# A change to a kernel

A Trainium2 kernel in Tile. Each change is traced through the code before it is run; then its result is given, and at the end why.

## The inputs

From the reference program:

~~~python
D_MODEL = 1024
BATCH = 1
SEQ = 256
DEPTH = 1
CTX_LEN = 256
GRID_W = 64
N_MIXERS = 2
EPS = 1e-6
N_MOD = 6
HG_EXPAND = 128
HG_HEADS = D_MODEL // HG_EXPAND
HG_DV = D_MODEL // HG_HEADS
HG_CHUNK = 64
N_HG_PROJ = 5
POOL_WINDOWS = (2, 4, 8, 16)
POOL_GROUPS = len(POOL_WINDOWS)
POOL_GDIM = D_MODEL // POOL_GROUPS
N_EXPERTS = 16
N_EXPERT_GROUPS = 4
EXPERTS_PER_GROUP = N_EXPERTS // N_EXPERT_GROUPS
TOP_K = 2
D_EXPERT = 256
DEPTH_2 = 4
CHUNK = 64
N_MIXERS_2 = 3
N_RET = (DEPTH_2 + 2) // 3
N_CONV = (DEPTH_2 + 1) // 3
N_SB = DEPTH_2 // 3
RET_HEADS = 4
RET_DK = D_MODEL // RET_HEADS
RET_DV = 2 * D_MODEL // RET_HEADS
ROPE_BASE = 10000.0
CONV_WIDTH = 31
SB_HEADS = 16
SB_DH = D_MODEL // SB_HEADS
SB_BLOCK = 128
D_FF = 4 * D_MODEL
_drawn_inputs = setup_inputs
def setup_inputs(seed=0):
    out = dict(first_inputs(seed))
    for name, value in second_inputs(seed + 1).items():
        if name != "x":
            out[name + "_2"] = value
    return out
def setup_inputs(seed=0):
    import zlib
    import numpy as np
    out = dict(_drawn_inputs(seed))
    spreads = {}
    factors = {'ctx': 3.501,
     'c_ctx': 4.236,
     'hg_lb_fwd': 2.786,
     'hg_lb_bwd': 2.729,
     'ret_q_norm_2': 3.88,
     'ret_k_norm_2': 3.925,
     'ret_gn_w_2': 4.004,
     'ret_gn_b_2': 7.964,
     'conv_pw1_b_2': 8.0,
     'conv_dw_b_2': 5.817,
     'conv_ln_w_2': 5.491,
     'conv_ln_b_2': 8.0,
     'conv_pw2_b_2': 7.091,
     'sb_q_norm_2': 8.0,
     'sb_k_norm_2': 26.847,
     'final_norm_2': 8.208}
    for name, (base, spread) in spreads.items():
        noise = np.random.default_rng([zlib.crc32(name.encode()), seed]).standard_normal(out[name].shape)
        drawn = base * np.exp(spread * noise) if base else spread * noise
        out[name] = __import__('jax').numpy.asarray(drawn.astype(out[name].dtype))
    for name, factor in factors.items():
        out[name] = (out[name] * factor).astype(out[name].dtype)
    return out
~~~

## The kernel

This version passes the check below. Parts that the changes do not touch are left out, as marked.

~~~python
import math
from contextlib import ExitStack, nullcontext
import numpy as np
import concourse.bass as bass
from concourse import mybir
from concourse.masks import make_identity
F32 = mybir.dt.float32
F32R = mybir.dt.float32r
BF16 = mybir.dt.bfloat16
I32 = mybir.dt.int32
AF = mybir.ActivationFunctionType
OP = mybir.AluOpType
AX = mybir.AxisListType
D = 1024
T = 256
EPS = 1e-6
NEXP = 16
# ... lines 18 to 23 stand in the diff
    def __init__(self, tc, a, ctx, dump=None):
# ... lines 25 to 35 stand in the diff
        self.n = 0
        self.traced = 0
        self.loaded = 0
        self.used = 0
        self.raw = {}
        self.spl = {}
        self.nchunks = a["w"].shape[0]
# ... lines 43 to 45 left out
    def t8(self, shape, dt=F32):
        return self.p8.tile(shape, dt, tag="t8", name=self.nm("t8"))
    def t4(self, shape, dt=F32):
        return self.p4.tile(shape, dt, tag="t4", name=self.nm("t4"))
    def t2(self, shape, dt=F32):
        return self.p2.tile(shape, dt, tag="t2", name=self.nm("t2"))
    def tiny(self, shape, dt=F32):
        return self.pt.tile(shape, dt, tag="tiny", name=self.nm("tiny"))
    def psum(self, shape):
# ... lines 55 to 67 stand in the diff
        lo = self.wp.tile([128, 1024], F32R, tag="lo", name=f"wlo_{i}")
        self.nc.scalar.activation(hi, r, AF.Copy)
        self.nc.vector.tensor_sub(lo, r, hi.bitcast(F32))
# ... lines 71 to 77 stand in the diff
        return [t.rearrange("p (k c) -> p k c", c=cols) for t in c]
    def mm_a(self, out, w, x, ks=range(8)):
        nc = self.nc
        wh, wl = w
        for i, (ww, j) in enumerate(((wh, 0), (wl, 0), (wh, 1))):
            for k in ks:
                nc.tensor.matmul(out, ww[:, k], x[j][:, k], start=(i == 0 and k == 0), stop=(i == 2 and k == 7))
    def mm_b(self, out, w, x, tok, k0, nk, first, last):
        nc = self.nc
        wh, wl = w
        for i, (ww, j) in enumerate(((wh, 0), (wl, 0), (wh, 1))):
            for k in range(nk):
                nc.tensor.matmul(out, x[j][:, k0 + k, tok], ww[:, k], start=(first and i == 0 and k == 0),
                                 stop=(last and i == 2 and k == nk - 1))
    def tok(self, tt):
        return slice(tt * 128, (tt + 1) * 128)
# ... lines 94 to 99 left out
    def step(self):
        for g in list(self.side):
            if next(g, StopIteration) is StopIteration:
                self.side.remove(g)
    def flush(self):
        while self.side:
            self.step()
# ... lines 107 to 112 left out
    def proj_tok(self, xs, evac, pt=None):
# ... lines 114 to 120 left out
    def proj_feat(self, x):
        p = self.psum([128, 2, 256])
        for mt in range(2):
            self.mm_a(p[:, mt], self.chunk(128), x)
        return p
    def new_acc(self):
        return [[self.psum([128, 512]) for _ in range(2)] for _ in range(2)]
    def out_chunks(self, srcs, acc, first=True, last=True, hold=0, done=None, step=(), tmajor=False):
        n = len(srcs)
        ws = []
        for c in range(n):
            ws.append(self.chunk(1024))
            if c < n - hold:
                for tt in range(2):
                    for half in range(2):
                        self.out_mm(acc, ws[c], srcs[c], tt, half, first and c == 0, last and c == n - 1)
            if c in step:
                self.step()
        order = [(tt, half) for tt in range(2) for half in range(2)]
        for tt, half in order if tmajor else sorted(order, key=lambda o: o[1]):
            for c in range(n - hold, n):
                self.out_mm(acc, ws[c], srcs[c], tt, half, first and c == 0, last and c == n - 1)
            if done is not None:
                with self.tc.high_priority(400):
                    done(tt, half)
# ... lines 146 to 148 left out
    def hilo(self, src, shape=None, hi=None, lo=None):
        hi_ = hi if hi is not None else self.t8(shape, F32R)
        lo_ = lo if lo is not None else self.t8(shape, F32R)
        self.nc.scalar.activation(hi_, src, AF.Copy)
        self.nc.vector.tensor_sub(lo_, src, hi_.bitcast(F32))
        return hi_, lo_
    def consts(self):
        nc, a, cp = self.nc, self.a, self.cp
        def c(name, shape, dt=F32):
            return cp.tile(shape, dt, tag=name, name=name)
        self.ident = c("ident", [128, 128])
# ... lines 160 to 163 left out
        nc.vector.memset(self.epsc, EPS)
        self.ones_q = c("ones_q", [128, 128])
        nc.vector.memset(self.ones_q, 1.0 / 256)
        self.ones_d = c("ones_d", [128, 128])
        nc.vector.memset(self.ones_d, 1.0 / 1024)
# ... lines 169 to 185 stand in the diff
    def bcast_row(self, i):
        t = self.t4([128, 1024])
        self.nc.gpsimd.dma_start(t, self.a["rows"][i:i + 1].partition_broadcast(128).rearrange("p a d -> p (a d)"))
        return t
    def rpow(self, e):
        r = self.tiny([128, e.shape[1]])
        self.nc.gpsimd.tensor_tensor(r, e, self.mhalf[:, :e.shape[1]], op=OP.pow)
        return r
# ... lines 194 to 202 stand in the diff
        e = self.tiny([128, 1])
        nc.vector.tensor_scalar(e, ms[:, 0:1], ms[:, 1:2], EPS, op0=OP.add, op1=OP.add)
        return e
    def norm_rstd(self, src):
        return self.rpow(self.mean_sq(src))
    def transposes(self, src, k0, n=4):
        pt = self.psum([128, n, 128])
        for k in range(n):
            self.nc.tensor.transpose(pt[:, k], src[:, (k0 + k) * 128:(k0 + k + 1) * 128], self.ident)
        return pt
    def mods(self):
        g = self.mods_gen()
        while True:
            try:
                next(g)
            except StopIteration as e:
                return e.value
# ... lines 220 to 246 left out
        pt = self.psum([128, 4, 2])
# ... lines 248 to 253 left out
    def mod_bcast(self, r, dst, brow, h):
        nc = self.nc
        s = slice(h * 512, (h + 1) * 512)
        if h == 0:
            nc.gpsimd.dma_start(dst, self.a["rows"][brow:brow + 1].partition_broadcast(128).rearrange("p a d -> p (a d)"))
        p = self.psum([128, 512])
        nc.tensor.matmul(p, self.sel4, r, start=True, stop=True)
        nc.vector.tensor_add(dst[:, s], p, dst[:, s])
    def later(self, fn, lag=1):
        def g():
            for _ in range(lag):
                yield
            fn()
        self.side.append(g())
    def first_mods(self):
        nc, cp = self.nc, self.cp
        cc = self.cc
        sg = self.tiny([128, 8, 2])
# ... lines 272 to 277 left out
    def norm_t(self, src_tile):
        nc = self.nc
        xt = self.t8([128, 8, 256])
        for tt in range(2):
            s = src_tile[:, tt]
            xs = self.t4([128, 1024])
            r = self.norm_rstd(s)
            nc.vector.tensor_scalar(xs, s, r[:, 0:1], None, op0=OP.mult)
            for h in range(2):
                pt = self.transposes(xs, 4 * h)
                nc.scalar.activation(xt[:, 4 * h:4 * h + 4, self.tok(tt)], pt, AF.Copy)
        return xt
    def modulate(self, xt, A, B, i, hl, half):
        nc = self.nc
        hi, lo = hl
# ... lines 293 to 297 left out
    def block_one(self):
        nc, cp = self.nc, self.cp
        self.first_mods()
        B1 = cp.tile([128, 8, 2], F32, tag="B1", name="B1")
        A1 = cp.tile([128, 8, 2], F32, tag="A1", name="A1")
        bm = self.col("bmod")
        ctx = self.t8([128, 2, 1024])
        nc.sync.dma_start(ctx, self.a["ctx"].rearrange("(t p) d -> p t d", p=128))
# ... lines 306 to 312 stand in the diff
        hc, hl = ([self.t8([128, 8, 256], F32R) for _ in range(2)] for _ in range(2))
        pt = [self.psum([128, 512]) for _ in range(4)]
        for h in range(2):
            r = self.mods()
            self.mod_cols(r, B1, bm[:, 0:8], h)
# ... lines 318 to 336 left out
    def hgrn(self, hc, hl):
        nc, cp = self.nc, self.cp
        lb = cp.tile([128, 2, 8], F32, tag="lb", name="lb")
        oml = cp.tile([128, 2, 8], F32, tag="oml", name="oml")
        lgt = self.col("lb").rearrange("p (d s h) -> p d s h", d=2, s=2)
        df = self.tiny([128, 2, 8])
# ... lines 343 to 352 stand in the diff
        vl = self.t8([128, 2, 1024])
        for cb in range(2):
            cs = slice(cb * 512, (cb + 1) * 512)
            def ev(i, tt, p):
                if i == 0:
                    nc.scalar.activation(vc[:, tt, cs], p, AF.Copy)
                else:
                    nc.vector.tensor_copy(vl[:, tt, cs], p)
            self.proj_tok([hc, hl], ev, None if cb else self.vpt)
        gs = {}
        def gproj(pr):
# ... lines 364 to 370 stand in the diff
        yl = self.t8([128, 8, 256], F32R)
        self.A2 = cp.tile([128, 8, 2], F32, tag="A2", name="A2")
        self.B2 = cp.tile([128, 8, 2], F32, tag="B2", name="B2")
        g1 = self.t4([128, 1024])
        bm = self.col("bmod")
        def a2(r, h):
            self.mod_cols(r, self.A2, bm[:, 32:40], h)
            self.mod_scale(self.A2, self.col("norm2"), h)
# ... lines 379 to 386 left out
        for pr in range(4):
            if pr:
                gproj(pr - 1)
            self.hgrn_pair(pr, hc, hl, vc, vl, gs, yh, yl, lb, oml, smask, ones)
        assert next(self.modg, None) is None
        r = self.mods()
        self.later(lambda r=r: a2(r, 0))
# ... lines 394 to 430 stand in the diff
        gate = lambda: self.after(self.last_exp) if pr else nullcontext()
        pq = self.proj_feat(hl)
        q = self.t2([128, 2, 256])
        with gate():
            nc.scalar.activation(q, pq, AF.Sigmoid)
# ... lines 436 to 438 left out
        for d in range(2):
            f = self.t4([128, 2, 2, 256])
            kk = self.t4([128, 2, 2, 256])
# ... lines 442 to 459 left out
    def hgrn_prep(self, d, q, f, kk, smask, ones):
# ... lines 461 to 463 left out
        cum = self.t2([128, 2, 256])
        cf = cum.rearrange("p a b -> p (a b)")
        ll = f[:, 1].rearrange("p m t -> p (m t)")
        for i in range(2):
# ... lines 468 to 476 stand in the diff
            nc.vector.memset(kc[:, :, 255:256], 1.0)
        else:
            nc.scalar.activation(kc[:, :, 1:256], R[:, :, 0:255], AF.Exp)
            nc.vector.memset(kc[:, :, 0:1], 1.0)
        nc.gpsimd.tensor_mul(kc, kc, kk[:, 0])
        c3 = cf.rearrange("p (c b) -> p c b", b=64)
# ... lines 483 to 492 left out
        nc.scalar.activation(ak, ak, AF.Exp, scale=-1.0)
# ... lines 494 to 500 left out
        kt = d4.rearrange("p (a c) b -> p a (c b)", a=2)
        nc.vector.tensor_mul(kt, kt, k3)
        return kc, aq, ak, cum, kt, el
    def hgrn_side(self, pr, heads, q, dirs, vc, vl, gs, yh, yl, smask, ones):
# ... lines 505 to 511 left out
        for tt in range(2):
# ... lines 513 to 535 left out
        S = {}
# ... lines 537 to 575 left out
        for tt in range(2):
# ... lines 577 to 583 left out
        nc.scalar.activation(sq, pof, AF.Square, scale=1.0 / math.sqrt(128.0))
        e = self.tiny([128, 4])
        nc.vector.tensor_reduce(e, sq, axis=AX.X, op=OP.add)
        nc.vector.tensor_scalar(e, e, EPS, None, op0=OP.add)
        r = self.rpow(e)
        nc.vector.tensor_mul(sq, pof, r.unsqueeze(2).to_broadcast([128, 4, 128]))
        yield
        pt = self.psum([128, 2, 256])
        for i in range(2):
            for tt in range(2):
# ... lines 594 to 689 stand in the diff
        v.tensor_tensor(w8[:, 3], s4[:, :, 2], s4[:, :, 3], op=OP.min)
        v.tensor_max(w8[:, 4], w8[:, 0], w8[:, 2])
        v.tensor_tensor(w8[:, 5], w8[:, 0], w8[:, 2], op=OP.min)
        v.tensor_max(w8[:, 6], w8[:, 1], w8[:, 3])
        v.tensor_max(w8[:, 6], w8[:, 5], w8[:, 6])
        v.tensor_add(w8[:, 7], w8[:, 4], w8[:, 6])
        g3 = w8[:, 7].rearrange("p (t g) -> p t g", g=4)
        bm = self.tiny([128, 2, 1])
        v.tensor_reduce(bm.rearrange("p t a -> p (t a)"), g3, axis=AX.X, op=OP.max)
        oh = self.tiny([128, 2, 4])
        v.tensor_tensor(oh, g3, bm.to_broadcast([128, 2, 4]), op=OP.is_equal)
        np_ = self.tiny([128, 2, 4])
        v.tensor_scalar(np_, oh, -1.0, 1.0, op0=OP.mult, op1=OP.add)
# ... lines 703 to 709 stand in the diff
            if i < 3:
                v.tensor_tensor(cn[:, i, :, i + 1:4], si.to_broadcast([128, 8, 3 - i]), s4[:, :, i + 1:4], op=OP.is_ge)
            if i > 0:
                v.tensor_tensor(cn[:, i, :, 0:i], si.to_broadcast([128, 8, i]), s4[:, :, 0:i], op=OP.is_gt)
        v.tensor_add(cn[:, 0:2], cn[:, 0:2], cn[:, 2:4])
        v.tensor_add(cn[:, 0], cn[:, 0], cn[:, 1])
# ... lines 716 to 765 stand in the diff
        wB = self.bcast_row(ROW[rowname])
        hn = (self.t8([128, 8, 256], F32R), self.t8([128, 8, 256], F32R))
        en = []
        ms = [self.tiny([128, 2]) for _ in range(2)]
        def done(tt, h):
            xt = self.x[:, tt]
            self.residual(acc, tt, h, scale)
            self.feat(tt, h, wB, hn)
            self.sq_half(xt, ms[tt], h)
            if h == 1:
                e = self.ecol()
                self.nc.vector.tensor_scalar(e, ms[tt][:, 0:1], ms[tt][:, 1:2], EPS, op0=OP.add, op1=OP.add)
                en.append(e)
        return (hn, en), done
    def residual(self, acc, tt, h, scale):
        s = slice(h * 512, (h + 1) * 512)
        xt = self.x[:, tt, s]
# ... lines 783 to 786 left out
    def last(self, acc, rowname, scale):
        nc = self.nc
        wB = self.bcast_row(ROW[rowname])
        def done(tt, h):
            self.residual(acc, tt, h, scale)
            if h == 0:
                return
            xt = self.x[:, tt]
            r = self.norm_rstd(xt)
            for h in range(2):
                s = slice(h * 512, (h + 1) * 512)
                o = self.t2([128, 512])
                nc.vector.scalar_tensor_tensor(o, xt[:, s], r[:, 0:1], wB[:, s], op0=OP.mult, op1=OP.mult)
                nc.sync.dma_start(self.a["out"][tt * 128:(tt + 1) * 128, s], o)
# ... lines 801 to 803 left out
        hn, en = hin
        r2 = []
        for tt in range(2):
# ... lines 807 to 809 left out
        acc = None
        pend = []
# ... lines 812 to 839 left out
        ws = [self.chunk(128) for _ in range(4)]
        for ks in (range(0, 4), range(4, 8)):
# ... lines 842 to 846 left out
        for tt in range(2):
# ... lines 848 to 854 left out
        for tt in range(2):
# ... lines 856 to 877 left out
        A = self.t2([128, 2, 256])
        B = self.t2([128, 2, 256])
# ... lines 880 to 884 left out
        pr = self.psum([128, 256])
# ... lines 886 to 890 left out
        nc.scalar.activation(rs, rs, AF.Exp, scale=-0.5)
# ... lines 892 to 909 left out
        py = [self.psum([128, 512]) for _ in range(2)]
# ... lines 911 to 914 left out
        for tt in range(2):
# ... lines 916 to 936 left out
        hn, en = hin
        rc = self.rcols(en)
        v = [self.t8([128, 2, 1024]) for _ in range(2)]
        for cb in range(4):
# ... lines 941 to 957 left out
        uh = [self.t8([128, 8, 256], F32R) for _ in range(2)]
        ul = [self.t8([128, 8, 256], F32R) for _ in range(2)]
# ... lines 960 to 967 left out
        pend = []
# ... lines 969 to 978 left out
        acc = self.new_acc()
        nxt, done = self.boundary(acc, rowname)
        srcs = [((uh[k // 8], ul[k // 8]), k % 8) for k in range(16)]
        self.out_chunks(srcs, acc, hold=4, done=done)
# ... lines 983 to 998 left out
        hn, en = hin
        rc = self.rcols(en)
# ... lines 1001 to 1033 left out
        pm = self.psum([128, 256])
# ... lines 1035 to 1049 left out
        nc.scalar.activation(rs, rs, AF.Exp, scale=-0.5)
# ... lines 1051 to 1055 left out
        ah = self.t8([128, 8, 256], F32R)
        al = self.t8([128, 8, 256], F32R)
# ... lines 1058 to 1061 left out
        acc = self.new_acc()
        pb = self.bcast_row(ROW["pw2b"])
        for tt in range(2):
            nc.gpsimd.tensor_add(self.x[:, tt], self.x[:, tt], pb)
        nxt, done = self.boundary(acc, rowname)
        self.out_chunks([((ah, al), k) for k in range(8)], acc, hold=4, done=done)
# ... lines 1068 to 1073 left out
        pr = self.psum([128, 2, 256])
# ... lines 1075 to 1078 left out
        nc.scalar.activation(rs, rs, AF.Exp, scale=-0.5)
# ... lines 1080 to 1088 left out
        py = None
# ... lines 1090 to 1123 left out
        self.hilo(py, hi=yh[:, s], lo=yl[:, s])
    def sb(self, hin, rowname):
        nc = self.nc
        hn, en = hin
        rc = self.rcols(en)
        v = self.t8([128, 2, 1024])
        for cb in range(2):
# ... lines 1131 to 1147 left out
        acc = self.new_acc()
        nxt, done = self.boundary(acc, rowname)
        self.out_chunks([((yh, yl), k) for k in range(8)], acc, hold=4, done=done)
        return nxt
    def run(self):
# ... lines 1153 to 1157 left out
        hn = (self.hn, self.en)
        d = self.dump or (lambda *_: None)
        hn = self.retention(hn, 0, "ffn0")
        hn = self.ffn(hn, "mix1")
        d(2, self.x)
        hn = self.conv(hn, "ffn1")
        d(3, self.x)
        hn = self.ffn(hn, "mix2")
        hn = self.sb(hn, "ffn2")
        d(4, self.x)
        hn = self.ffn(hn, "mix3")
        hn = self.retention(hn, 1, "ffn3")
# ... lines 1170 to 1180 left out
def _pack_a(w):
    c = w.shape[1]
    return w.reshape(8, 128, c // 128, 128).transpose(2, 1, 0, 3).reshape(c // 128, 128, 1024)
def _pack_b(w):
    k, c = w.shape
    return w.reshape(k // 256, 2, 128, c // 512, 512).transpose(3, 0, 2, 1, 4).reshape(-1, 128, 1024)
def _pack_o(w):
    return w.reshape(-1, 128, 1024)
def _stream(i):
# ... lines 1190 to 1194 left out
    for p in range(4):
        if p:
            out.append(gq[2 * p - 2:2 * p])
        out.append(q[2 * p:2 * p + 2])
        out += [zf[2 * p:2 * p + 2], zb[2 * p:2 * p + 2]]
    out.append(gq[6:])
# ... lines 1201 to 1210 stand in the diff
        q, k, g = _pack_a(w[:, 0:D]), _pack_a(w[:, D:2 * D]), _pack_a(w[:, 4 * D:])
        for h in range(RH):
            out.extend([q[2 * h:2 * h + 2], k[2 * h:2 * h + 2]])
        out.append(g)
        out.append(_pack_o(i["ret_w_out_2"][j]))
# ... lines 1216 to 1238 left out
    return np.ascontiguousarray(np.concatenate(out, axis=0))
# ... lines 1240 to 1256 left out
    return np.ascontiguousarray(np.concatenate([parts[n] for n in COLS], axis=1))
def _tables():
    f = np.float32
    half = 128
    inv = np.power(f(10000.0), -np.arange(half, dtype=f) / f(half)).astype(f)
    ang = (np.arange(T, dtype=f)[:, None] * inv[None, :]).astype(f)
    trig = np.stack([np.cos(ang).T, np.sin(ang).T], axis=1).astype(f)
    lg = np.log(1.0 - np.exp2(-5.0 - np.arange(RH)))
# ... lines 1265 to 1267 left out
    dec = np.where(vis[None], np.exp(lg[:, None, None] * np.abs(t - s)[None]), 0.0)
    decay = np.concatenate([dec[:, 0:128, :], dec[:, 128:, 128:]], axis=2).transpose(1, 0, 2).astype(f)
    tri = np.zeros((128, 192), np.int32)
    r = np.arange(128)
    for b in range(2):
        tri[64 * b:64 * b + 64, 64 * b:64 * b + 64] = np.triu(np.ones((64, 64)))
# ... lines 1274 to 1287 stand in the diff
    out["wm"] = np.ascontiguousarray(i["w_mod"][0].reshape(2, 4, 128, 12, 512).transpose(3, 0, 2, 1, 4)[[0, 2, 1, 3] + list(range(4, 12))]
                                     .reshape(24, 128, 2048))
    out["colv"] = _cols(i)
    out["x"] = np.ascontiguousarray(i["x"][0])
    out["ctx"] = np.ascontiguousarray(i["ctx"][0])
    out["cc"] = np.ascontiguousarray(np.stack([i["c"][0], i["c_ctx"]]).reshape(2, 8, 128).transpose(2, 1, 0))
# ... lines 1294 to 1319 left out
~~~

## The check

Each version is built for the chip and then run in the instruction-level simulator with its race detector on. The run must end, and the outputs must be finite and agree with the reference within bounds. A version can fail by a data race, a semaphore race, a deadlock, NaN or inf, wrong values, a read of memory that it has not written, or a refusal by the build. The simulator fills memory that was never written with NaN and refuses most reads of bytes that still belong to an earlier tile. Tile gives a tile its slot at its first write; tiles of one tag take their slots in the order in which the code first writes them, while other ready work may be reordered; a deadlock over slots is found when the kernel is built.

## Change 1, to the kernel above

~~~diff
--- before.py
+++ after.py
@@ -18,6 +18,8 @@
 RH = 4
 SBH = 16
 TAPS = 31
+NRAW = 5
+NSPL = 4
 PAD = TAPS - 1
 BIG = 1e30
 class Build:
@@ -25,11 +27,11 @@
         self.tc, self.nc, self.a, self.dump = tc, tc.nc, a, dump
         pool = lambda **k: ctx.enter_context(tc.tile_pool(**k))
         self.cp = pool(name="cp", bufs=1)
-        self.wp = pool(name="wp", bufs=5)
+        self.wp = pool(name="wp", bufs=NSPL)
         self.p8 = pool(name="p8", bufs=9)
         self.p4 = pool(name="p4", bufs=5)
         self.p2 = pool(name="p2", bufs=16)
-        self.pt = pool(name="pt", bufs=12)
+        self.pt = pool(name="pt", bufs=16)
         self.pe = pool(name="pe", bufs=8)
         self.ps = pool(name="ps", bufs=8, space=bass.MemoryType.PSUM)
         self.side = []
@@ -55,13 +57,13 @@
         return self.ps.tile(shape, F32, tag="ps", name=self.nm("ps"))
     def load_chunk(self):
         i = self.loaded
-        r = self.wp.tile([128, 1024], F32, tag="raw", bufs=3, name=f"raw_{i}")
+        r = self.wp.tile([128, 1024], F32, tag="raw", bufs=NRAW, name=f"raw_{i}")
         self.nc.sync.dma_start(r, self.a["w"][i])
         self.raw[i] = r
         self.loaded += 1
     def split_chunk(self):
         i = self.traced
-        while self.loaded <= min(i + 2, self.nchunks - 1):
+        while self.loaded <= min(i + NRAW - 1, self.nchunks - 1):
             self.load_chunk()
         r = self.raw.pop(i)
         hi = self.wp.tile([128, 1024], F32R, tag="hi", name=f"whi_{i}")
@@ -71,7 +73,7 @@
         self.spl[i] = (hi, lo)
         self.traced += 1
     def chunk(self, cols):
-        while self.traced <= min(self.used + 3, self.nchunks - 1):
+        while self.traced <= min(self.used + NSPL - 2, self.nchunks - 1):
             self.split_chunk()
         c = self.spl.pop(self.used)
         self.used += 1
@@ -169,17 +171,25 @@
         self.x = c("x", [128, 2, 1024])
         self.colv = c("colv", [128, a["colv"].shape[1]])
         nc.sync.dma_start(self.colv, a["colv"])
-        self.sel2 = c("sel2", [128, 2])
-        nc.sync.dma_start(self.sel2, a["sel2"])
+        self.sel16 = c("sel16", [128, 16])
+        nc.sync.dma_start(self.sel16, a["sel16"])
+        self.sel2 = self.sel16[:, 0:2]
         self.sel4 = c("sel4", [128, 128])
-        nc.vector.tensor_copy(self.sel4, self.sel2[:, 0:1].to_broadcast([128, 128]))
+        nc.vector.tensor_copy(self.sel4, self.sel16[:, 0:1].to_broadcast([128, 128]))
     def late_consts(self):
         nc, a, cp = self.nc, self.a, self.cp
         for n, shape, dt in (("tri", [128, 192], I32), ("trig", [128, 2, 256], F32), ("negu", [128, 2, 128], F32),
-                             ("blk", [128, 128], F32), ("dmask", [128, 32], F32), ("mbias", [128, 384], F32)):
+                             ("blk", [128, 128], F32), ("dmask", [128, 32], F32), ("mbias", [128, 384], F32), ("sort", [128, 2, 128], F32)):
             t = cp.tile(shape, dt, tag=n, name=n)
             nc.sync.dma_start(t, a[n])
             setattr(self, n, t)
+        self.rw = cp.tile([128, 8, 32], F32, tag="rw", name="rw")
+        nc.gpsimd.memset(self.rw, 0.0)
+        nc.gpsimd.dma_start(self.rw[:, :, 0:16], a["rw"])
+        self.rb = cp.tile([128, 16], F32, tag="rb", name="rb")
+        nc.gpsimd.dma_start(self.rb, a["rb"].partition_broadcast(128).rearrange("p a d -> p (a d)"))
+        self.ones1 = cp.tile([128, 128], F32, tag="ones1", name="ones1")
+        nc.gpsimd.memset(self.ones1, 1.0)
     def col(self, name):
         o, n = COLS[name]
         return self.colv[:, o:o + n]
@@ -194,9 +204,10 @@
     def sq_half(self, src, ms, h):
         junk = self.t2([128, 512])
         self.nc.scalar.activation(junk, src[:, h * 512:(h + 1) * 512], AF.Square, scale=1.0 / 32, accum_out=ms[:, h:h + 1])
-    def mean_sq(self, src, ms=None):
-        nc = self.nc
-        if ms is None:
+    def mean_sq(self, src):
+        nc = self.nc
+        ms = src
+        if src.shape[-1] > 2:
             ms = self.tiny([128, 2])
             for h in range(2):
                 self.sq_half(src, ms, h)
@@ -306,7 +317,7 @@
         nc.sync.dma_start(self.x, self.a["x"].rearrange("(t p) d -> p t d", p=128))
         for _ in range(4):
             self.load_mod()
-        while self.loaded < 3:
+        while self.loaded < NRAW:
             self.load_chunk()
         xc = self.norm_t(ctx)
         xl = self.norm_t(self.x)
@@ -343,10 +354,9 @@
         nc.vector.tensor_sub(df, lgt[:, :, 0], lgt[:, :, 1])
         nc.scalar.activation(lb, df, AF.Sigmoid)
         nc.scalar.activation(oml, df, AF.Sigmoid, scale=-1.0)
-        smask = cp.tile([128, 2, 512], BF16, tag="smask", name="smask")
+        smask = cp.tile([128, 576], BF16, tag="smask", name="smask")
         nc.vector.memset(smask, 1.0)
-        nc.vector.memset(smask[:, 0].rearrange("p (a b) -> p a b", b=64)[:, :, 0:1], 0.0)
-        nc.vector.memset(smask[:, 1].rearrange("p (a b) -> p a b", b=64)[:, :, 63:64], 0.0)
+        nc.vector.memset(smask.rearrange("p (a b) -> p a b", b=64)[:, :, 0:1], 0.0)
         ones = cp.tile([128, 256], BF16, tag="ones", name="ones")
         nc.vector.memset(ones, 1.0)
         vc = self.t8([128, 2, 1024])
@@ -364,7 +374,8 @@
             g = self.t2([128, 2, 256])
             p = self.proj_feat(hl)
             with self.after(self.last_exp):
-                nc.scalar.activation(g, p, AF.Silu)
+                nc.scalar.activation(g, p, AF.Sigmoid)
+            nc.vector.scalar_tensor_tensor(g, p, self.col("gnorm"), g, op0=OP.mult, op1=OP.mult)
             gs[pr] = g
             self.step()
         yh = self.t8([128, 8, 256], F32R)
@@ -394,37 +405,51 @@
         self.step()
         gproj(3)
         r2 = self.mods()
-        self.later(lambda: a2(r2, 1))
+        self.later(lambda: a2(r2, 1), 2)
+        self.step()
+        self.g2 = self.t4([128, 1024])
+        for h in range(2):
+            r = self.mods()
+            self.later(lambda r=r, h=h: self.mod_bcast(r, self.g2, 1, h), 2)
+            self.step()
         self.step()
         acc = self.new_acc()
-        h2h = self.t8([128, 8, 256], F32R)
-        h2l = self.t8([128, 8, 256], F32R)
-        xs = {}
+        uh = self.t8([128, 8, 256], F32R)
+        ul = self.t8([128, 8, 256], F32R)
+        self.xr = []
+        ms = [self.tiny([128, 2]) for _ in range(2)]
         def done(tt, h):
-            xt = self.x[:, tt]
             s = slice(h * 512, (h + 1) * 512)
+            ks = slice(4 * h, 4 * h + 4)
+            xt = self.x[:, tt, s]
             nc.vector.tensor_mul(acc[tt][h], acc[tt][h], g1[:, s])
-            nc.vector.tensor_add(xt[:, s], acc[tt][h], xt[:, s])
-            if h == 0:
-                return
-            r = self.norm_rstd(xt)
-            xs = self.t4([128, 1024])
-            for h in range(2):
-                s = slice(h * 512, (h + 1) * 512)
-                ks = slice(4 * h, 4 * h + 4)
-                nc.vector.tensor_scalar(xs[:, s], xt[:, s], r[:, 0:1], None, op0=OP.mult)
-                pt = self.transposes(xs, 4 * h)
-                hh = self.t2([128, 4, 128])
-                for k in range(4):
-                    kk = 4 * h + k
-                    nc.vector.tensor_scalar(hh[:, k], pt[:, k], self.A2[:, kk, 0:1], self.B2[:, kk, 0:1], op0=OP.mult, op1=OP.add)
-                self.hilo(hh, hi=h2h[:, ks, self.tok(tt)], lo=h2l[:, ks, self.tok(tt)])
+            nc.vector.tensor_add(xt, acc[tt][h], xt)
+            self.hilo(self.transposes(xt, 0), hi=uh[:, ks, self.tok(tt)], lo=ul[:, ks, self.tok(tt)])
+            self.sq_half(self.x[:, tt], ms[tt], h)
+            if h == 1:
+                self.xr.append(self.norm_rstd(ms[tt]))
+        self.router_prep()
         srcs = [((yh, yl), k) for k in range(8)]
         self.out_chunks(srcs[:4], acc, last=False, step=(0, 1, 2, 3))
         self.flush()
         self.out_chunks(srcs[4:], acc, first=False, hold=4, done=done, tmajor=True)
-        self.h2 = (h2h, h2l)
-        self.g2r = [self.mods() for _ in range(2)]
+        self.u = (uh, ul)
+    def router_prep(self):
+        nc, cp = self.nc, self.cp
+        v = nc.vector
+        p = self.psum([128, 1])
+        for k in range(8):
+            o = 32 * (k % 4)
+            nc.tensor.matmul(p[o:o + 32], self.rw[:, k], self.B2[:, k, 0:1], start=(k < 4), stop=(k > 3), tile_position=(0, o))
+        cb = self.t2([128, 128])
+        v.tensor_copy(cb, p.to_broadcast([128, 128]))
+        q = self.psum([128, 16])
+        nc.tensor.matmul(q, cb, self.sel16, start=True, stop=True)
+        self.rc = cp.tile([128, 16], F32, tag="rc", name="rc")
+        v.tensor_copy(self.rc, q)
+        v.tensor_mul(self.rw, self.rw, self.A2[:, :, 0:1].to_broadcast([128, 8, 32]))
+        self.rwhl = [cp.tile([128, 8, 32], F32R, tag=n, name=n) for n in ("rwh", "rwl")]
+        self.hilo(self.rw, hi=self.rwhl[0], lo=self.rwhl[1])
     def hgrn_pair(self, pr, hc, hl, vc, vl, gs, yh, yl, lb, oml, smask, ones):
         nc = self.nc
         heads = (2 * pr, 2 * pr + 1)
@@ -468,9 +493,9 @@
             o, z = (R[:, i, ::-1], f[:, 0, i, ::-1]) if d == 0 else (R[:, i], f[:, 0, i])
             nc.vector.tensor_tensor_scan(o, ones, z, 0.0, op0=OP.mult, op1=OP.add)
         if d == 0:
-            nc.vector.tensor_tensor_scan(cf, smask[:, 0], ll, 0.0, op0=OP.mult, op1=OP.add)
+            nc.vector.tensor_tensor_scan(cf, smask[:, 0:512], ll, 0.0, op0=OP.mult, op1=OP.add)
         else:
-            nc.vector.tensor_tensor_scan(cf[:, ::-1], smask[:, 1, ::-1], ll[:, ::-1], 0.0, op0=OP.mult, op1=OP.add)
+            nc.vector.tensor_tensor_scan(cf[:, ::-1], smask[:, 1:513][:, ::-1], ll[:, ::-1], 0.0, op0=OP.mult, op1=OP.add)
         kc = self.t2([128, 2, 256])
         if d == 0:
             nc.scalar.activation(kc[:, :, 0:255], R[:, :, 1:256], AF.Exp)
@@ -594,96 +619,244 @@
                 nc.tensor.transpose(pt[:, i, self.tok(tt)], sq[:, 2 * tt + i], self.ident)
         s = slice(2 * pr, 2 * pr + 2)
         y = self.t2([128, 2, 256])
-        nc.vector.scalar_tensor_tensor(y, pt, self.col("gnorm"), gs[pr], op0=OP.mult, op1=OP.mult)
+        nc.vector.tensor_mul(y, pt, gs[pr])
         self.hilo(y, hi=yh[:, s], lo=yl[:, s])
     def moe(self):
         nc, cp = self.nc, self.cp
         v = nc.vector
-        self.moe_started = False
-        h2 = self.h2
-        rw = self.t4([128, 8, 128])
-        nc.gpsimd.memset(rw, 0.0)
-        nc.gpsimd.dma_start(rw[:, :, 0:16], self.a["rw"])
-        rh = self.t4([128, 8, 128], F32R)
-        rl = self.t4([128, 8, 128], F32R)
-        self.hilo(rw, hi=rh, lo=rl)
+        base = self.used
+        u = self.u
         pl = self.psum([128, 256])
-        n = 0
-        for ww, j in ((rh, 0), (rl, 0), (rh, 1)):
+        for i, (ww, j) in enumerate(((0, 0), (1, 0), (0, 1))):
             for k in range(8):
-                nc.tensor.matmul(pl, ww[:, k], h2[j][:, k], start=(n == 0), stop=(n == 23))
-                n += 1
-        self.side.append(self.moe_router(pl))
-        g2 = self.t4([128, 1024])
+                o = 32 * (k % 4)
+                nc.tensor.matmul(pl[o:o + 32], self.rwhl[ww][:, k], u[j][:, k], start=(i == 0 and k < 4), stop=(i == 2 and k > 3),
+                                 tile_position=(0, o))
+        g2 = self.g2
         self.fgB = self.bcast_row(ROW["final"])
         self.fwB = self.bcast_row(ROW["mix0"])
         nc.gpsimd.tensor_mul(self.fwB, self.fwB, self.fgB)
-        for h in range(2):
-            self.later(lambda h=h: self.mod_bcast(self.g2r[h], g2, 1, h), 2)
+        self.xg = [self.t8([128, 2, 1024], F32R) for _ in range(2)]
+        with self.tc.high_priority(300):
+            wt, oh = self.moe_router(pl)
+        for tt in range(2):
+            xs = self.t4([128, 1024])
+            v.tensor_scalar(xs, self.x[:, tt], self.xr[tt][:, 0:1], None, op0=OP.mult)
+            self.hilo(xs, hi=self.xg[0][:, tt], lo=self.xg[1][:, tt])
+        pr = self.psum([128, 8])
+        oh8 = oh.rearrange("p t g -> p (t g)")
+        nc.tensor.matmul(pr, self.sort[:, 0], oh8, start=True, stop=False)
+        nc.tensor.matmul(pr[:, 4:8], self.ones1, oh[:, 0], start=False, stop=True)
+        pm = cp.tile([128, 8], F32, tag="pm", name="pm")
+        v.scalar_tensor_tensor(pm, pr, 1.0, oh8, op0=OP.add, op1=OP.mult)
+        G = self.t4([128, 8, 128], F32R)
+        v.tensor_tensor(G, self.sort[:, 1].unsqueeze(1).to_broadcast([128, 8, 128]), pm.unsqueeze(2).to_broadcast([128, 8, 128]), op=OP.is_equal)
+        pc = self.psum([128, 4])
+        for tt in range(2):
+            nc.tensor.matmul(pc, self.ones1, oh[:, tt], start=(tt == 0), stop=(tt == 1))
+        xg = self.moe_gather(G)
+        mx = self.tiny([128, 1])
+        v.tensor_reduce(mx, pc, axis=AX.X, op=OP.max)
+        mxi = cp.tile([128, 1], I32, tag="mxi", name="mxi")
+        v.tensor_copy(mxi, mx)
+        most = nc.values_load(mxi[0:1, 0:1], min_val=0, max_val=T)
+        pg = self.psum([128, 16])
+        for g in range(4):
+            for tt in range(2):
+                nc.tensor.matmul(pg[:, 4 * g:4 * g + 4], G[:, 4 * tt + g].bitcast(F32), wt[:, tt, 4 * g:4 * g + 4], start=(tt == 0), stop=(tt == 1))
+        cw = cp.tile([128, 16], F32, tag="cw", name="cw")
+        v.tensor_copy(cw, pg)
+        S = self.t8([128, 4, 256], F32R)
+        def transpose_g():
+            for q in range(2):
+                p = self.psum([128, 2, 256])
+                for g in range(2):
+                    for tt in range(2):
+                        nc.tensor.transpose(p[:, g, self.tok(tt)], G[:, 4 * tt + 2 * q + g].bitcast(F32), self.ident)
+                nc.scalar.activation(S[:, 2 * q:2 * q + 2], p, AF.Copy)
+        tk = None
+        def scatter(b, y, tt, half):
+            s = slice(half * 512, (half + 1) * 512)
+            for j in range(2):
+                nc.tensor.matmul(tk[tt][half], S[:, b, self.tok(tt)], y[j][:, s], start=(b == 0 and j == 0), stop=(b == 3 and j == 1))
+        def split_y(acc, y, half):
+            s = slice(half * 512, (half + 1) * 512)
+            self.hilo(acc[half], hi=y[0][:, s], lo=y[1][:, s])
+        def down(aT, acc, e, halves, ws):
+            for half in halves:
+                s = slice(half * 512, (half + 1) * 512)
+                for kt in range(2):
+                    wh, wl = ws[kt]
+                    for i, (ww, j) in enumerate(((wh, 0), (wl, 0), (wh, 1))):
+                        nc.tensor.matmul(acc[half], aT[j][:, kt], ww[:, 0, s], start=(e % 4 == 0 and kt == 0 and i == 0),
+                                         stop=(e % 4 == 3 and kt == 1 and i == 2))
+        def turn(a):
+            pt = self.psum([128, 2, 128])
+            for k in range(2):
+                nc.tensor.transpose(pt[:, k], a[:, k * 128:(k + 1) * 128], self.ident)
+            aT = (self.t2([128, 2, 128], F32R), self.t2([128, 2, 128], F32R))
+            self.hilo(pt, hi=aT[0], lo=aT[1])
+            return aT
+        a = None
         acc = None
-        pend = []
-        evac = []
-        def flush_evac():
-            while evac:
-                e, sg = evac.pop(0)
-                nc.gpsimd.tensor_mul(sg, sg, self.cB[e // 8][:, e % 8].unsqueeze(1).to_broadcast([128, 2, 256]))
-                ah = self.t2([128, 2, 256], F32R)
-                al = self.t2([128, 2, 256], F32R)
-                self.hilo(sg, hi=ah, lo=al)
-                pend.extend([((ah, al), 0), ((ah, al), 1)])
+        y = None
         for e in range(NEXP):
-            pg = self.proj_feat(h2)
-            self.step()
-            pu = self.proj_feat(h2)
-            sg = self.t2([128, 2, 256])
-            nc.scalar.activation(sg, pg, AF.Silu)
-            v.tensor_mul(sg, pu, sg)
-            self.step()
-            evac.append((e, sg))
-            if e < 2:
-                continue
-            if e == 2:
-                self.flush()
-                acc = self.new_acc()
-            self.out_pend(pend, acc, e, 2)
-            flush_evac()
-        self.out_pend(pend, acc, NEXP, len(pend) - 4)
+            b = e // 4
+            p = self.psum([128, 512])
+            for c in range(4):
+                self.mm_b(p, self.chunk(512), (xg[0][c // 2], xg[1][c // 2]), self.tok(b), 2 * c % 4, 2, c == 0, c == 3)
+                if c == 1 and a is not None:
+                    aT = turn(a)
+            if e == 0:
+                transpose_g()
+            if a is not None:
+                if e % 4 == 1:
+                    acc = [self.psum([128, 512]) for _ in range(2)]
+                down(aT, acc, e - 1, range(2), [self.chunk(1024) for _ in range(2)])
+            sg = self.t2([128, 256])
+            nc.scalar.activation(sg, p[:, 0:256], AF.Silu)
+            a = self.t2([128, 256])
+            v.scalar_tensor_tensor(a, p[:, 256:512], cw[:, e:e + 1], sg, op0=OP.mult, op1=OP.mult)
+            if y is not None:
+                if tk is None:
+                    tk = self.new_acc()
+                for tt in range(2):
+                    for half in range(2):
+                        scatter(b - 1, y, tt, half)
+                y = None
+            if e % 4 == 0 and e:
+                y = (self.t4([128, 1024], F32R), self.t4([128, 1024], F32R))
+                for half in range(2):
+                    split_y(acc, y, half)
+            if e == 4:
+                with self.tc.If(most > 128):
+                    self.moe_rest(base, wt, pm)
+                gf = self.t4([128, 1024])
+                nc.gpsimd.tensor_mul(gf, g2, self.fwB)
+                xf = self.t8([128, 2, 1024])
+                for tt in range(2):
+                    nc.gpsimd.tensor_mul(xf[:, tt], self.x[:, tt], self.fwB)
+        aT = turn(a)
+        ws = [self.chunk(1024) for _ in range(2)]
+        y = (self.t4([128, 1024], F32R), self.t4([128, 1024], F32R))
+        for half in range(2):
+            down(aT, acc, NEXP - 1, [half], ws)
+            split_y(acc, y, half)
         self.hn = (self.t8([128, 8, 256], F32R), self.t8([128, 8, 256], F32R))
         self.en = []
-        def done(tt, h):
+        for half in range(2):
+            for tt in range(2):
+                scatter(3, y, tt, half)
+        for half in range(2):
+            s = slice(half * 512, (half + 1) * 512)
+            for tt in range(2):
+                with self.tc.high_priority(400):
+                    t = self.t2([128, 512])
+                    v.tensor_mul(t, tk[tt][half], gf[:, s])
+                    v.tensor_add(t, t, xf[:, tt, s])
+                    self.feat_t(tt, half, t, self.hn)
+        for half in range(2):
+            s = slice(half * 512, (half + 1) * 512)
+            for tt in range(2):
+                v.tensor_mul(tk[tt][half], tk[tt][half], g2[:, s])
+                v.tensor_add(self.x[:, tt, s], tk[tt][half], self.x[:, tt, s])
+        for tt in range(2):
             xt = self.x[:, tt]
-            s = slice(h * 512, (h + 1) * 512)
-            v.tensor_mul(acc[tt][h], acc[tt][h], g2[:, s])
-            v.tensor_add(xt[:, s], acc[tt][h], xt[:, s])
-            self.feat(tt, h, self.fwB, self.hn)
-            if h == 1:
-                e2 = self.mean_sq(xt)
-                r2 = self.rpow(e2)
-                for h in range(2):
-                    s = slice(h * 512, (h + 1) * 512)
-                    v.scalar_tensor_tensor(xt[:, s], xt[:, s], r2[:, 0:1], self.fgB[:, s], op0=OP.mult, op1=OP.mult)
-                e3 = self.mean_sq(xt)
-                e = self.ecol()
-                v.tensor_mul(e, e2, e3)
-                self.en.append(e)
-        self.out_chunks(pend, acc, first=False, hold=4, done=done)
+            e2 = self.mean_sq(xt)
+            r2 = self.rpow(e2)
+            for h in range(2):
+                s = slice(h * 512, (h + 1) * 512)
+                v.scalar_tensor_tensor(xt[:, s], xt[:, s], r2[:, 0:1], self.fgB[:, s], op0=OP.mult, op1=OP.mult)
+            e3 = self.mean_sq(xt)
+            e = self.ecol()
+            v.tensor_mul(e, e2, e3)
+            self.en.append(e)
+    def moe_gather(self, G):
+        nc = self.nc
+        src = self.xg
+        xg = [[self.t8([128, 4, 512], F32R) for _ in range(2)] for _ in range(2)]
+        Gt = G.rearrange("p (t s) c -> p t (s c)", t=2)
+        for k in range(8):
+            p = self.psum([128, 512])
+            for tt in range(2):
+                for j in range(2):
+                    nc.tensor.matmul(p, src[j][:, tt, k * 128:(k + 1) * 128], Gt[:, tt], start=(tt == 0 and j == 0), stop=(tt == 1 and j == 1))
+            t = self.t2([128, 512])
+            A, B = self.A2[:, k, 0:1], self.B2[:, k, 0:1]
+            if k % 2:
+                nc.vector.tensor_scalar(t, p, A, B, op0=OP.mult, op1=OP.add)
+            else:
+                nc.scalar.activation(t, p, AF.Identity, scale=A, bias=B)
+            self.hilo(t, hi=xg[0][k // 4][:, k % 4], lo=xg[1][k // 4][:, k % 4])
+        return xg
+    def moe_rest(self, base, wt, pm):
+        nc = self.nc
+        v = nc.vector
+        w = self.a["w"]
+        h2 = self.t8([128, 8, 256])
+        ov = self.tiny([128, 2])
+        v.tensor_reduce(ov, pm.rearrange("p (t g) -> p t g", t=2), axis=AX.X, op=OP.max)
+        v.tensor_scalar(ov, ov, 128.5, None, op0=OP.is_gt)
+        acc = self.new_acc()
+        p = [self.psum([128, 512]) for _ in range(2)]
+        pt = self.psum([128, 2, 128])
+        wb = [self.t8([128, 2, 1024]) for _ in range(2)]
+        sg = self.t2([128, 256])
+        aT = self.t2([128, 2, 128])
+        cw = self.tiny([128, 1])
+        n = 0
+        for k in range(8):
+            pk = p[k % 2][:, 0:256]
+            for tt in range(2):
+                for j in range(2):
+                    nc.tensor.matmul(pk[:, self.tok(tt)], self.xg[j][:, tt, k * 128:(k + 1) * 128].bitcast(F32), self.ident, start=(j == 0), stop=(j == 1))
+            v.tensor_scalar(h2[:, k], pk, self.A2[:, k, 0:1], self.B2[:, k, 0:1], op0=OP.mult, op1=OP.add)
+        def load(i):
+            nonlocal n
+            t = wb[n % 2]
+            n += 1
+            nc.sync.dma_start(t, w[base + i:base + i + 2].rearrange("c p f -> p c f"))
+            return t
+        for e in range(NEXP):
+            gu = 4 + 6 * (e - 1) if e else 0
+            for q in range(2):
+                t = load(gu + 2 * q).rearrange("p c (k f) -> p (c k) f", k=2)
+                for tt in range(2):
+                    for k in range(4):
+                        nc.tensor.matmul(p[tt], h2[:, 4 * q + k, self.tok(tt)], t[:, k], start=(q == 0 and k == 0), stop=(q == 1 and k == 3))
+            t = load(8 + 6 * e if e < NEXP - 1 else 94)
+            for tt in range(2):
+                nc.scalar.activation(sg, p[tt][:, 0:256], AF.Silu)
+                v.tensor_mul(cw, wt[:, tt, e:e + 1], ov[:, tt:tt + 1])
+                v.scalar_tensor_tensor(sg, p[tt][:, 256:512], cw[:, 0:1], sg, op0=OP.mult, op1=OP.mult)
+                for k in range(2):
+                    nc.tensor.transpose(pt[:, k], sg[:, k * 128:(k + 1) * 128], self.ident)
+                nc.scalar.activation(aT, pt, AF.Copy)
+                for half in range(2):
+                    for k in range(2):
+                        nc.tensor.matmul(acc[tt][half], aT[:, k], t[:, k, half * 512:(half + 1) * 512], start=(e == 0 and k == 0),
+                                         stop=(e == NEXP - 1 and k == 1))
+        for tt in range(2):
+            for half in range(2):
+                s = slice(half * 512, (half + 1) * 512)
+                v.tensor_mul(acc[tt][half], acc[tt][half], self.g2[:, s])
+                v.tensor_add(self.x[:, tt, s], acc[tt][half], self.x[:, tt, s])
     def moe_router(self, pl):
         nc, cp = self.nc, self.cp
         v = nc.vector
-        lg = self.t2([16, 256])
-        nc.scalar.activation(lg, pl[0:16], AF.Copy)
-        yield
+        lg = self.t2([128, 256])
+        nc.scalar.activation(lg, pl, AF.Copy)
         plt = self.psum([128, 2, 16])
         for tt in range(2):
-            nc.tensor.transpose(plt[:, tt], lg[:, self.tok(tt)], self.ident[0:16, 0:16])
+            nc.tensor.matmul(plt[:, tt], lg[:, self.tok(tt)], self.sel16, start=True, stop=True)
         s = self.tiny([128, 2, 16])
-        nc.scalar.activation(s, plt, AF.Sigmoid)
+        for tt in range(2):
+            v.scalar_tensor_tensor(s[:, tt], plt[:, tt], self.xr[tt][:, 0:1], self.rc, op0=OP.mult, op1=OP.add)
+        nc.scalar.activation(s, s, AF.Sigmoid)
         sel = self.tiny([128, 2, 16])
-        rb = cp.tile([128, 16], F32, tag="rb", name="rb")
-        nc.gpsimd.dma_start(rb, self.a["rb"].partition_broadcast(128).rearrange("p a d -> p (a d)"))
-        v.tensor_add(sel, s, rb.unsqueeze(1).to_broadcast([128, 2, 16]))
+        v.tensor_add(sel, s, self.rb.unsqueeze(1).to_broadcast([128, 2, 16]))
         s4 = sel.rearrange("p t (g j) -> p (t g) j", j=4)
-        w8 = self.tiny([128, 8, 8])
+        w8 = self.t2([128, 8, 8])
         v.tensor_max(w8[:, 0], s4[:, :, 0], s4[:, :, 1])
         v.tensor_tensor(w8[:, 1], s4[:, :, 0], s4[:, :, 1], op=OP.min)
         v.tensor_max(w8[:, 2], s4[:, :, 2], s4[:, :, 3])
@@ -703,7 +876,7 @@
         v.tensor_mul(np_[:, :, 1:2], np_[:, :, 0:1], np_[:, :, 1:2])
         v.tensor_mul(np_[:, :, 2:3], np_[:, :, 1:2], np_[:, :, 2:3])
         v.tensor_mul(oh[:, :, 1:4], oh[:, :, 1:4], np_[:, :, 0:3])
-        cn = self.tiny([128, 4, 8, 4])
+        cn = self.t2([128, 4, 8, 4])
         v.memset(cn, 0.0)
         for i in range(4):
             si = s4[:, :, i:i + 1]
@@ -716,50 +889,24 @@
         mk = self.tiny([128, 8, 4])
         v.tensor_scalar(mk, cn[:, 0], 2.0, None, op0=OP.is_lt)
         v.tensor_mul(mk, mk, oh.rearrange("p t g -> p (t g)").unsqueeze(2).to_broadcast([128, 8, 4]))
-        wt = self.tiny([128, 2, 16])
+        wt = cp.tile([128, 2, 16], F32, tag="wt", name="wt")
         v.tensor_mul(wt, s, mk.rearrange("p (t g) j -> p t (g j)", t=2))
         dn = self.tiny([128, 2])
         v.tensor_reduce(dn, wt, axis=AX.X, op=OP.add)
         rd = self.tiny([128, 2])
         v.reciprocal(rd, dn)
         v.tensor_mul(wt, wt, rd.unsqueeze(2).to_broadcast([128, 2, 16]))
-        c48 = self.tiny([128, 2, 48])
-        v.memset(c48, 0.0)
-        ch = self.tiny([128, 2, 16], F32R)
-        v.tensor_copy(ch, wt)
-        v.tensor_copy(c48[:, :, 0:16], ch.bitcast(F32))
-        v.tensor_sub(c48[:, :, 32:48], wt, ch.bitcast(F32))
-        yield
-        yield
-        pc = self.psum([128, 256])
-        for tt in range(2):
-            nc.tensor.transpose(pc[0:48, self.tok(tt)], c48[:, tt], self.ident)
-        cT = self.t2([48, 256], F32R)
-        nc.scalar.activation(cT, pc[0:48], AF.Copy)
-        yield
-        es = self.t8([48, 16, 128], F32R)
-        v.tensor_copy(es, self.ident[0:48, 0:16].unsqueeze(2).to_broadcast([48, 16, 128]))
-        v.tensor_copy(es[32:48], self.ident[32:48, 32:48].unsqueeze(2).to_broadcast([16, 16, 128]))
-        cB = [self.t8([128, 8, 256]) for _ in range(2)]
-        for q in range(8):
-            p = self.psum([128, 2, 256])
-            for j in range(2):
-                nc.tensor.matmul(p[:, j], es[:, 2 * q + j], cT, start=True, stop=True)
-            nc.scalar.activation(cB[q // 4][:, 2 * (q % 4):2 * (q % 4) + 2], p, AF.Copy)
-        self.cB = cB
-    def out_pend(self, pend, acc, e, n):
-        if pend and n > 0:
-            self.out_chunks(pend[:n], acc, first=not self.moe_started, last=False)
-            self.moe_started = True
-            del pend[:n]
+        return wt, oh
     def ecol(self):
         return self.pe.tile([128, 1], F32, tag="ecol", name=self.nm("ecol"))
     def feat(self, tt, h, wB, hn):
         nc = self.nc
         s = slice(h * 512, (h + 1) * 512)
-        ks = slice(4 * h, 4 * h + 4)
         xs = self.t2([128, 512])
         nc.vector.tensor_mul(xs, self.x[:, tt, s], wB[:, s])
+        self.feat_t(tt, h, xs, hn)
+    def feat_t(self, tt, h, xs, hn):
+        ks = slice(4 * h, 4 * h + 4)
         pt = self.transposes(xs, 0)
         self.hilo(pt, hi=hn[0][:, ks, self.tok(tt)], lo=hn[1][:, ks, self.tok(tt)])
     def boundary(self, acc, rowname, scale=None):
@@ -1201,10 +1348,10 @@
     out.append(_pack_o(i["hg_w_out"][0]))
     g, u, dn = (i[n][0] for n in ("moe_w_gate", "moe_w_up", "moe_w_down"))
     for e in range(NEXP):
-        out += [_pack_a(g[e]), _pack_a(u[e])]
-        if e > 2:
-            out.append(_pack_o(dn[e - 3]))
-    out += [_pack_o(dn[e]) for e in range(NEXP - 3, NEXP)]
+        out.append(_pack_b(np.concatenate([g[e], u[e]], axis=1)))
+        if e:
+            out.append(_pack_o(dn[e - 1]))
+    out.append(_pack_o(dn[NEXP - 1]))
     def ret(j):
         w = i["ret_w_in_2"][j]
         out.append(_pack_b(w[:, 2 * D:4 * D]))
@@ -1274,14 +1421,15 @@
         tri[64 * b:64 * b + 64, 128:192] = np.tril(np.ones((64, 64)))
     tri[0:64, 64:128] = 1
     tri[64:128, 0:64] = 1
-    sel2 = ((r[:, None] % 32 % 2 == np.arange(2)[None, :]) & (r[:, None] % 32 < 2)).astype(f)
+    sel16 = (r[:, None] % 32 == np.arange(16)[None, :]).astype(f)
+    sort = np.stack([(r[:, None] < r[None, :]).astype(f), np.broadcast_to((r + 1).astype(f), (128, 128))], axis=1)
     negu = np.stack([-(r[:, None] >= r[None, :]).astype(f), -np.ones((128, 128), f)], axis=1)
     blk = ((r[:, None] // 64) == (r[None, :] // 64)).astype(f) / f(64)
     mb = np.where(r[:, None] < r[None, :], 0.0, -BIG).astype(f)
     mbias = np.concatenate([mb, np.zeros((128, 128), f), mb], axis=1)
     dmask = ((r[:, None] % 32) == np.arange(32)[None, :]).astype(f)
     c = np.ascontiguousarray
-    return {"dmask": dmask, "trig": c(trig), "decay": c(decay), "tri": tri, "sel2": sel2, "negu": c(negu), "blk": c(blk), "mbias": c(mbias)}
+    return {"dmask": dmask, "trig": c(trig), "decay": c(decay), "tri": tri, "sel16": sel16, "sort": c(sort), "negu": c(negu), "blk": c(blk), "mbias": c(mbias)}
 def _arrays(i):
     out = _tables()
     out["w"] = _stream(i)
~~~

### Trace

1. Hunks in order.
 - NRAW=5, NSPL=4: tag "raw" goes from 3 to 5 slots, "hi"/"lo" from 5 to 4; lookahead changes. `pt` goes from 12 to 16 slots.
 - `sel16` replaces `sel2`; new constants `sort`, `rw`, `rb`, `ones1`.
 - `mean_sq` accepts a [128,2] pair.
 - `smask` becomes one [128,576] row.
 - `gproj` uses Sigmoid and folds in gnorm; `y` drops gnorm.
 - The end of hgrn moves g2 forward, stores raw transposed x as `uh`/`ul`, and adds `router_prep`.
 - `moe` becomes a sorted gather of 128 slots per group, with a fallback `moe_rest` under `If`.
 - The router loses its yields; `feat` is split; expert gate and up weights are packed by `_pack_b`.

2. Chunk slots. With `hold=4` the fourth held chunk is b+3, and `traced <= used + 2` splits up to b+5: six traced chunks for four slots. The old code traced up to b+6, seven for five. The four held chunks fit; b+4 and b+5 wait for matmuls that need only b..b+3 and the sources. No cycle arises. `ws = [self.chunk(128) for _ in range(4)]` also needs exactly four. Raw loads: split i loads up to i+4, five slots, and the split releases each. Whether an omitted line holds five chunks cannot be seen.

3. Space. hi/lo/raw: 5·8+3·4 = 52 KiB before, 4·8+5·4 = 52 KiB after. New constants: sort 1024, rw 1024, ones1 512, rwh/rwl 2048, about 350 bytes of small tiles; smask gives back 896. That is about +4.1 KB. `tiny` falls from at least 512 bytes × 12 (cn) to 128 × 16 among printed users, about −4.1 KB. Growth is essentially zero.

4. sel16. Column 0 is r%32==0 and column 1 is r%32==1, equal to the old sel2 columns, so sel4 and the mods are unchanged. smask[:,0:512] is zero at 0, 64, ...; smask[:,1:513] is zero at j=63, ..., 511. Both masks agree with the old ones.

5. Are A2 and B2 complete when `router_prep` reads them? `a2(r2,1)` has lag 2: the step after `later` is trip one, the step in h=0 is two, the step in h=1 runs it. A2 is traced before router_prep. B2's writer is omitted, but the remaining mods are scale and gate halves, so its halves precede in the modulation order. g2 half 0 runs at the following step, half 1 in the later steps or flush.

6. router_prep. Four column tiles o=0,32,64,96 with M=32 fill all 128 rows. `start=(k<4)` clears each quadrant once, and the Trainium skill's PSUM page makes bits independent per quadrant. cbᵀ·sel16 sums the four partials onto each token row. rw columns 16:32 are zeroed by memset before the DMA fills 0:16. `rw` is scaled by A2 only after the matmuls read it. The float32r router matmul with `tile_position=(0,o)` starts its output at partition o, matching the column tile; the Trainium skill does not say that float32r refuses column tiling. Some refusal risk stays.

7. Router algebra. plt sums quadrants; s = sigmoid(plt·rstd + rc), and rc is rwᵀB2. This equals the old logits on normalised, modulated x. Each DVE instruction has one PSUM tensor at most: plt with rc, pr with oh8, p with g.

8. Ranks. sort[:,0] gives the exclusive prefix; `pr[:,4:8]` adds tile 0's count with start=False on bits already set. pm = (rank+1)·oh. G compares with c+1, so rank 0 lands in slot 0, non-members (0) nowhere, ranks above 127 nowhere.

9. Experts. `_pack_b` of [1024,512] gives four chunks, chunk c holding k=2c,2c+1; `xg[..][c//2]`, `2*c%4` gives k0=0,2,0,2. Order: gu0 at 0, gu1 at 4, dn0 at 8, gu2 at 10, dn1 at 14, gu15 at 88, dn14 at 92, dn15 at 94. The loop consumes four, then two for e-1; moe_rest uses 4+6(e-1), 8+6e and 94. All agree.

10. Down and scatter. acc is created at e=1,5,9,13 with start at expert 0,4,8,12; split at e=4,8,12 and at the end. y of group b-1 is scattered at e=5,9,13, with b-1=0,1,2, then 3. tk starts at b=0 and stops at b=3. PSUM peak: tk 4, acc 2, p 1, pt 1 = 8 banks; p(e-1) is freed before turn needs a(e-1). It fits.

11. t4, five slots. At e=4: g2, fgB, fwB, two y = 5; gf is sixth. It waits for y's scatter at e=5, which needs S, y and tk, none of which depends on gf. Once xf has read fwB, g2+fgB+gf+two y = 5. No cycle.

12. moe_rest PSUM: acc 4, p 2, pt 1 = 7; p and acc of e=4 have been read, and tk does not exist before e=5. Fits.

13. t8, nine slots, in moe_rest. Live before: self.xg 2, gathered xg 4, S 1 = 7. h2 is eighth, wb[0] ninth, wb[1] tenth. Does it get a slot? `self.xg` is last read in the h2 loop, traced before the first `load`. Its release depends on its accessors, all traced by then, so a slot comes free if a release inside the conditional block counts there. If the release of an outer tile is placed after the block, the second load would wait on its own block and the build would report a deadlock. Printed lines do not settle this, so it stays the main risk.

14. moe_rest values. It sums hi and lo by identity matmul, applies A2/B2, masks weights by pm>128.5, and adds into x before xf reads x. Tokens in slots have weight zero there, so none counts twice. If no group exceeds 128 the block is skipped and x is untouched.

15. Final norm. `feat_t` uses tk·gf + x·fwB = (tk·g2+x)·fwB, before tk is overwritten by g2. The writes to tk follow those reads in the traced order, so Tile orders them.

16. Weighing. No arithmetic, flag or index fault appears. The open points are wb[1] as the tenth t8 tile inside the `If` (deadlock at build) and float32r with column tiling. Riskiest new access: the second `load` into wb[1], closed by self.xg's last read in `self.xg[j][:, tt, ...].bitcast(F32)` standing before it. The forecast is a pass, with a slot deadlock as the chief alternative.

Verdict before the run: it passes the check (chance of passing: 62 in 100).

### Result

The version deadlocked.

~~~text
DeadlockException: Deadlock detected!
Tile t8_410_3831 (needed by I-3830, BassTileConditionalBlock from kernel.py::732) is waiting for a slot of tag 't8' of pool 'p8' (bufs=9); only 7 of that tag's slots are held (by t8_335_3245, t8_336_3246, t8_354_3315, t8_355_3316, t8_356_3317, t8_357_3318, t8_376_3420), but this control-flow block can't start until as many are free as its body uses.
Tile t4_424_4519 (needed by I-4520, InstTensorTensor from kernel.py::735) is waiting for a slot of tag 't4' of pool 'p4' (bufs=5); all of that tag's slots are held by t4_286_2892, t4_333_3240, t4_334_3242, t4_408_3824, t4_409_3825.
Tile whi_80_4558 (needed by I-4560, InstActivation from kernel.py::71) is waiting for a slot of tag 'hi' of pool 'wp' (bufs=4); all of that tag's slots are held by whi_76_3798, whi_77_3804, whi_78_4527, whi_79_4539.
Tile raw_85_4568 (needed by I-4569, InstDMACopy from kernel.py::61) is waiting for a slot of tag 'raw' of pool 'wp' (bufs=5); all of that tag's slots are held by raw_80_3796, raw_81_3802, raw_82_4525, raw_83_4537, raw_84_4556.
If the tiles on a line above must be live at the same time, raise bufs= for their tag or give some of them another tag.
  line 1464, in kernel: with tile.TileContext(nc) as tc, ExitStack() as ctx:
~~~

## Trying a fix

Step 13 found it: t8_410_3831 is one of the block's three t8 tiles, while seven of nine slots are held and only two are free. The t4, hi and raw lines wait behind that block. The repair must cut the body to two, so `wb` becomes one buffer.

~~~diff
--- before.py
+++ after.py
@@ -801,9 +801,8 @@
         p = [self.psum([128, 512]) for _ in range(2)]
         pt = self.psum([128, 2, 128])
-        wb = [self.t8([128, 2, 1024]) for _ in range(2)]
+        wb = self.t8([128, 2, 1024])
         sg = self.t2([128, 256])
         aT = self.t2([128, 2, 128])
         cw = self.tiny([128, 1])
-        n = 0
         for k in range(8):
             pk = p[k % 2][:, 0:256]
@@ -813,7 +812,5 @@
             v.tensor_scalar(h2[:, k], pk, self.A2[:, k, 0:1], self.B2[:, k, 0:1], op0=OP.mult, op1=OP.add)
         def load(i):
-            nonlocal n
-            t = wb[n % 2]
-            n += 1
+            t = wb
             nc.sync.dma_start(t, w[base + i:base + i + 2].rearrange("c p f -> p c f"))
             return t
~~~

`h2` and `wb` take the two free slots: 7 + 2 = 9. Every `load` result is fully read by matmuls before the next `load`, and Tile orders the overwriting DMA after those reads. The block's 7 PSUM tiles fit in 8. `gf` waits only for the scatter at e=5, and later t8 users peak at 8. The remaining risk is a fault hidden so far, such as a build refusal of float32r with column tiles. A pass is likelier. Chance of passing: 77 in 100.

The patched version was refused by the build.

~~~text
DOES NOT COMPILE: (Matmult: I-3217)Source Kernel "kernel:"File "kernel.py",line 633 [INTERNAL_ERROR] [NCC_IXCG864] ISA check failed
 6# 0x0000557221F8A59B in bin/walrus_driver
[cut]
~~~

### A second try, on top of the first

The first try's deadlock is gone; a build fault it hid now shows. The excerpt, cut at its end, reports NCC_IXCG864 for Matmult I-3217 at line 633. Counting from the second-hunk header, that is the router's `nc.tensor.matmul(pl[o:o + 32], ...)` in `moe`. The change made it a float32r matmul with 32 stationary columns and `tile_position=(0, o)`. The Trainium skill's PSUM page says float32r forces the full column-group mask, which does not fit a 32-column tile at a nonzero position. The old router padded its weights to 128 columns. The repair must feed this matmul float32 operands, as `router_prep` does with the same tiles: `self.rw` against the bitcast high and low parts. Padding would cost 6 KiB more and lose the quadrants. The other printed float32r stationary operands have 128 columns. `rwhl` then has no reader and goes.

~~~diff
--- before.py
+++ after.py
@@ -449,6 +449,4 @@
         v.tensor_copy(self.rc, q)
         v.tensor_mul(self.rw, self.rw, self.A2[:, :, 0:1].to_broadcast([128, 8, 32]))
-        self.rwhl = [cp.tile([128, 8, 32], F32R, tag=n, name=n) for n in ("rwh", "rwl")]
-        self.hilo(self.rw, hi=self.rwhl[0], lo=self.rwhl[1])
     def hgrn_pair(self, pr, hc, hl, vc, vl, gs, yh, yl, lb, oml, smask, ones):
         nc = self.nc
@@ -628,8 +626,8 @@
         u = self.u
         pl = self.psum([128, 256])
-        for i, (ww, j) in enumerate(((0, 0), (1, 0), (0, 1))):
+        for j in range(2):
             for k in range(8):
                 o = 32 * (k % 4)
-                nc.tensor.matmul(pl[o:o + 32], self.rwhl[ww][:, k], u[j][:, k], start=(i == 0 and k < 4), stop=(i == 2 and k > 3),
+                nc.tensor.matmul(pl[o:o + 32], self.rw[:, k], u[j][:, k].bitcast(F32), start=(j == 0 and k < 4), stop=(j == 1 and k > 3),
                                  tile_position=(0, o))
         g2 = self.g2
~~~

The operands become float32 in the form `router_prep` uses, so the float32r column tile is gone. Each quadrant still gets one start and then accumulates; high plus low times the full weight keeps every product, so logits stay accurate. Two constant tiles, 2 KiB per partition, are freed, and no slot count grows. A second refusal of another instruction, or a value fault not yet reached, remains possible. A pass is likelier. Chance of passing: 77 in 100.

The patched version passed the check.

The last run passed, in the simulator and not on a chip. It confirms float32 operands with these column tiles; it does not separate the 32 columns from the nonzero positions, and no printed line shows the fallback was entered. The patch cures the fault, giving up the two alternating load buffers and the router's float32r split. The first try's "must cut the body to two" is too strong: the message also names raising `bufs=` or giving some tiles another tag.

## Why change 1 failed

The message gives the first rule: a conditional block starts when as many slots are free as its body uses. `self.xg` is read inside, so its slots come free only after the block. The old `moe` had no `If`.

The second fault, refused by the build, was a float32r matmul placed on a 32-column tile. The message names only the instruction and a failed ISA check. Float32r forces the whole column group, which does not fit a 32-column tile at a nonzero position, and the same tile positions with float32 operands passed. The old router gave no `tile_position`.

On a chip. The build stops while the instructions are being ordered, so no program exists and nothing reaches a chip.

The trace in hindsight. Step 13 counted correctly, "h2 is eighth, wb[0] ninth, wb[1] tenth", and even described the failing case, but left it open. Step 16 leaned on `self.xg`'s last read standing before the second `load`, as if a read inside the `If` could release an outer tile while the same block is running. A conditional body is scheduled as one unit, so its needs count together, and no order of reads within it helps.

Step 11's "No cycle" for `gf` follows the code taken alone, but it left out that the `scatter` of `y` follows the block. Step 12's PSUM count holds: the patched version passed with those seven tiles in the body.

Step 6 named the second fault as a refusal risk, but judged it by the output's start partition alone. The forced column group of float32r, on the Trainium skill's PSUM page, and the old padding to 128 columns both spoke against the change. The verdict took neither risk as decisive.

To carry over. When a change adds a Tile `If`, add the slots its body uses, per tag, to those that cannot come free before it starts, among them the slot of every outer tile that the body still reads; the sum must not exceed `bufs`. When it adds `tile_position` with 32-column tiles, check the operand dtype as well: float32 was accepted here, float32r refused.
